# Reworked load schedule, tail reduction, PSUM layout and output path of a full-batch column sum

A Trainium2 kernel in Tile, reviewed for correctness before it was run.

## The reference

~~~python
import numpy as np
def setup_inputs():
    batch, seq, dim = 32, 1024, 2048
    return {
        "grad_output": np.random.randn(batch, seq, dim).astype(np.float32),
    }
def reference(grad_output: np.ndarray) -> np.ndarray:
    return np.sum(grad_output, axis=(0, 1)).astype(np.float32)
import numpy as _np_drawn
_drawn = setup_inputs
def setup_inputs():
    _np_drawn.random.seed(23049383)
    return _drawn()
~~~

## The kernel before

This version passed the check below.

~~~python
from contextlib import ExitStack
import concourse.bass as bass
import concourse.tile as tile
from concourse import bass_utils, mybir
from concourse._compat import with_exitstack
P = 128
SLOTS = 3
TILE = 8
TILES = 30
WIDE = 4
DIRECT = 13
LAST = (1, 1)
LOOPS = 9
LANES = 4
FILLER = 256
LEFT = ((0, 512, 1), (512, 512, 2), (1024, 512, 3))
RIGHT = ((1536, 256, 0), (1792, 256, 1))
@with_exitstack
def kernel_body(
    ctx: ExitStack,
    tc: tile.TileContext,
    grad_output: bass.AP,
    out: bass.AP,
):
    nc = tc.nc
    fp32 = mybir.dt.float32
    D = out.shape[-1]
    flat = grad_output.rearrange("b s d -> (b s) d")
    R = flat.shape[0]
    assert (1 + TILE * TILES + DIRECT + sum(LAST)) * P == R
    assert TILES == SLOTS * (LOOPS + 1) and (DIRECT - 1) % LANES == 0
    const_pool = ctx.enter_context(tc.tile_pool(name="const", bufs=1))
    psum_pool = ctx.enter_context(tc.tile_pool(name="psum", bufs=1, space=bass.MemoryType.PSUM))
    ring = const_pool.tile([P, SLOTS * TILE * D], fp32)
    head = const_pool.tile([P, D], fp32)
    ones = const_pool.tile([P, 1], fp32)
    warm = const_pool.tile([1, 1], fp32)
    res = head[0:1, :]
    psum = psum_pool.tile([P, 6 * 512], fp32)
    one, vec, end, used, mm, cp, done = (
        tc.alloc_semaphore(n) for n in ("one", "vec", "end", "used", "mm", "cp", "done")
    )
    head_in = tc.alloc_semaphore("head")
    slot_in = [tc.alloc_semaphore(f"slot{s}") for s in range(SLOTS)]
    row_in = [tc.alloc_semaphore(f"row{j}") for j in range(LANES + 1)]
    last_in = [tc.alloc_semaphore(f"last{i}") for i in range(2 * len(LAST))]
    def rows(at, m):
        return ring[:, at * D : (at + m) * D]
    at_row = 0
    loads = []
    def load(m, dst, lane, after=None, first=None, lo=0, hi=D):
        nonlocal at_row
        if first is None:
            first = at_row
            at_row += P * m
        src = flat[first : first + P * m].rearrange("(p m) d -> p m d", p=P)[:, :, lo:hi]
        loads.append((dst.rearrange("p (m d) -> p m d", m=m), src, lane, after))
    load(1, head[:], head_in)
    for k in range(TILES):
        s = k % SLOTS
        load(TILE, rows(s * TILE, TILE), slot_in[s], (vec, k - 2) if k >= SLOTS else None)
    load(1, rows(LANES, 1), row_in[LANES], (vec, TILES - 2))
    for i in range(DIRECT - 1):
        j = i % LANES
        load(1, rows(j, 1), row_in[j], (used, i - LANES + 1) if i >= LANES else (vec, TILES - 2))
    cut = RIGHT[0][0]
    final = []
    at = (SLOTS * TILE - WIDE) * D
    for lo, hi, pieces in ((0, cut, LEFT), (cut, D, RIGHT)):
        first = at_row
        for m in LAST:
            lane = last_in[len(final)]
            n = m * (hi - lo)
            load(m, ring[:, at : at + n], lane, (end, 1), first, lo, hi)
            final.append((at, m, lo, hi, pieces, lane))
            first += P * m
            at += n
    def issue(dst, src, lane, after):
        dma = nc.sync.dma_start(out=dst, in_=src)
        if after is not None:
            dma._wait_ge(*after)
        dma.then_inc(lane, 16)
    section = tc.tile_critical(no_gpsimd_drain=True)
    section.__enter__()
    for x in loads:
        issue(*x)
    nc.gpsimd.memset(ones[:], 1.0).then_inc(one, 1)
    def take(engine, lane):
        engine.wait_ge(lane, 16).then_inc(lane, -16)
    def vadd(at, other, n):
        return nc.vector.tensor_add(out=rows(at, n), in0=rows(at, n), in1=other)
    def settle():
        nc.vector.drain(fusable=False)
    def fold(at, n):
        return vadd(at, rows(at + n, n), n)
    def tile_sum(s):
        at, before = s * TILE, (s - 1) % SLOTS * TILE
        take(nc.vector, slot_in[s])
        settle()
        vadd(at, rows(before, WIDE), WIDE).then_inc(vec, 1)
        settle()
        return fold(at, WIDE)
    take(nc.vector, slot_in[0])
    fold(0, WIDE)
    nc.vector.wait_ge(head_in, 16)
    settle()
    vadd(0, head[:], 1)
    with nc.vector.Fori(0, LOOPS):
        for s in (1, 2, 0):
            tile_sum(s)
    tile_sum(1)
    tile_sum(2).then_inc(end, 1)
    at = (SLOTS - 1) * TILE
    settle()
    fold(at, 2)
    settle()
    fold(at, 1).then_inc(end, 1)
    sums = {}
    for b, (lo, n, g) in enumerate(LEFT + RIGHT):
        sums[lo] = psum[32 * g : 32 * g + 1, 512 * b : 512 * b + n]
    ready = {}
    def add(at, pieces, base=0, wait=None, used=None, start=False, stop=False):
        for lo, n, g in pieces:
            x = at + lo - base
            mat = nc.tensor.matmul(sums[lo], lhsT=ones[:], rhs=ring[:, x : x + n], start=start, stop=stop)
            if wait is not None:
                mat._wait_ge(*wait)
                wait = None
            if stop:
                mat.then_inc(mm, 1)
                ready[lo] = len(ready) + 1
        if used is not None:
            mat.then_inc(used, 1)
    nc.tensor.wait_ge(one, 1)
    add(LANES * D, LEFT + RIGHT, wait=(row_in[LANES], 16), start=True)
    with nc.tensor.Fori(0, (DIRECT - 1) // LANES):
        for j in range(LANES):
            take(nc.tensor, row_in[j])
            if FILLER:
                nc.tensor.matmul(
                    psum[0:1, 5 * 512 : 5 * 512 + FILLER], lhsT=ones[:], rhs=ring[:, j * D : j * D + FILLER], start=True, stop=True
                )
            add(j * D, LEFT + RIGHT, used=used)
    add((SLOTS - 1) * TILE * D, LEFT + RIGHT, wait=(end, 2))
    for f, (at, m, lo, hi, pieces, lane) in enumerate(final):
        for j in range(m):
            stop = f % len(LAST) == len(LAST) - 1 and j == m - 1
            add(at + j * (hi - lo), pieces, lo, wait=None if j else (lane, 16), stop=stop)
    nc.scalar.copy(out=warm[:], in_=ones[0:1, :])._wait_ge(one, 1)
    for k, (lo, n, g) in enumerate(LEFT + RIGHT):
        copy = nc.vector.tensor_copy if k % 2 else nc.scalar.copy
        copy(out=res[:, lo : lo + n], in_=sums[lo])._wait_ge(mm, ready[lo]).then_inc(cp, 1)
    nc.sync.dma_start(out=out[None, :], in_=res)._wait_ge(cp, len(ready)).then_inc(done, 16)
    section.__exit__(None, None, None)
    with tc.tile_critical(no_gpsimd_drain=True):
        nc.sync.wait_ge(done, 16)
_INS = ['grad_output']
_OUTS = [((2048,), 'float32')]
def kernel(**inputs):
    import numpy as _np
    import concourse.bacc as _bacc
    import concourse.tile as _tile
    from concourse import mybir as _mybir
    from concourse.bass_utils import run_bass_kernel_spmd as _run
    nc = _bacc.Bacc("TRN2", target_bir_lowering=False, num_devices=1)
    arrays, args = {}, []
    for name in _INS:
        a = _np.ascontiguousarray(inputs[name])
        if a.dtype.kind in "iu":
            a = a.astype(_np.int64)
        arrays[f"in_{name}_dram"] = a
        args.append(nc.dram_tensor(f"in_{name}_dram", a.shape, _mybir.dt.from_np(a.dtype), kind="ExternalInput").ap())
    for i, (shape, dtype) in enumerate(_OUTS):
        dt = _mybir.dt.from_np(_np.dtype(dtype))
        args.append(nc.dram_tensor(f"out_{i}_dram", shape, dt, kind="ExternalOutput").ap())
    with _tile.TileContext(nc) as tc:
        kernel_body(tc, *args)
    r = _run(nc, [arrays], core_ids=[0])
    got = tuple(r.results[0][f"out_{i}_dram"] for i in range(len(_OUTS)))
    return got[0]
~~~

## The change

The kernel sums a 32768 x 2048 fp32 matrix over its rows. It streams the rows through a three-slot SBUF ring, folds the tiles on the vector engine, and collapses partitions with matmuls against a ones column. The change starts the first row load ahead of the critical section, begins the ring with a four-row tile, and shrinks the running sum step by step (3, 2, 1 rows) over the last three tiles. It packs the five partial results into two PSUM banks by quadrant, so that one scalar copy and one vector copy evacuate them and two DMAs store the result.

~~~diff
--- before.py
+++ after.py
@@ -5,17 +5,18 @@
 from concourse._compat import with_exitstack
 P = 128
 SLOTS = 3
 TILE = 8
+FIRST = 4
 TILES = 30
 WIDE = 4
-DIRECT = 13
-LAST = (1, 1)
+SINGLES = 9
+LAST = 2
 LOOPS = 9
 LANES = 4
 FILLER = 256
-LEFT = ((0, 512, 1), (512, 512, 2), (1024, 512, 3))
-RIGHT = ((1536, 256, 0), (1792, 256, 1))
+LEFT = ((0, 512, 0), (512, 512, 1), (1024, 512, 2))
+RIGHT = ((1536, 256, 2), (1792, 256, 3))
 @with_exitstack
 def kernel_body(
     ctx: ExitStack,
     tc: tile.TileContext,
@@ -26,25 +27,23 @@
     fp32 = mybir.dt.float32
     D = out.shape[-1]
     flat = grad_output.rearrange("b s d -> (b s) d")
     R = flat.shape[0]
-    assert (1 + TILE * TILES + DIRECT + sum(LAST)) * P == R
-    assert TILES == SLOTS * (LOOPS + 1) and (DIRECT - 1) % LANES == 0
+    assert (1 + FIRST + TILE * TILES + SINGLES + LAST) * P == R
+    assert TILES == SLOTS * (LOOPS + 1) and SINGLES % LANES == 1
     const_pool = ctx.enter_context(tc.tile_pool(name="const", bufs=1))
     psum_pool = ctx.enter_context(tc.tile_pool(name="psum", bufs=1, space=bass.MemoryType.PSUM))
     ring = const_pool.tile([P, SLOTS * TILE * D], fp32)
     head = const_pool.tile([P, D], fp32)
     ones = const_pool.tile([P, 1], fp32)
     warm = const_pool.tile([1, 1], fp32)
-    res = head[0:1, :]
-    psum = psum_pool.tile([P, 6 * 512], fp32)
-    one, vec, end, used, mm, cp, done = (
-        tc.alloc_semaphore(n) for n in ("one", "vec", "end", "used", "mm", "cp", "done")
-    )
-    head_in = tc.alloc_semaphore("head")
+    seen = const_pool.tile([1, 1], fp32)
+    psum = psum_pool.tile([P, 3 * 512], fp32)
+    names = ("one", "zero", "vec", "step", "used", "mm", "left", "right", "done")
+    one, zero, vec, step, used, mm, left, right, done = (tc.alloc_semaphore(n) for n in names)
     slot_in = [tc.alloc_semaphore(f"slot{s}") for s in range(SLOTS)]
     row_in = [tc.alloc_semaphore(f"row{j}") for j in range(LANES + 1)]
-    last_in = [tc.alloc_semaphore(f"last{i}") for i in range(2 * len(LAST))]
+    last_in = [tc.alloc_semaphore(f"last{i}") for i in range(2 * LAST)]
     def rows(at, m):
         return ring[:, at * D : (at + m) * D]
     at_row = 0
     loads = []
@@ -54,107 +53,124 @@
             first = at_row
             at_row += P * m
         src = flat[first : first + P * m].rearrange("(p m) d -> p m d", p=P)[:, :, lo:hi]
         loads.append((dst.rearrange("p (m d) -> p m d", m=m), src, lane, after))
-    load(1, head[:], head_in)
+    head_load = nc.sync.dma_start(out=head[:], in_=flat[:P]).ins
+    at_row = P
+    load(FIRST, rows(0, FIRST), slot_in[0])
     for k in range(TILES):
-        s = k % SLOTS
-        load(TILE, rows(s * TILE, TILE), slot_in[s], (vec, k - 2) if k >= SLOTS else None)
-    load(1, rows(LANES, 1), row_in[LANES], (vec, TILES - 2))
-    for i in range(DIRECT - 1):
-        j = i % LANES
-        load(1, rows(j, 1), row_in[j], (used, i - LANES + 1) if i >= LANES else (vec, TILES - 2))
+        s = (k + 1) % SLOTS
+        load(TILE, rows(s * TILE, TILE), slot_in[s], (vec, k - 1) if k > 1 else None)
+    free = (vec, TILES - 1)
+    at = TILE
+    single_at = [at + LANES] + [at + j for j in range(LANES)]
+    for i in range(SINGLES):
+        j = 0 if i == 0 else 1 + (i - 1) % LANES
+        load(1, rows(single_at[j], 1), row_in[j], (used, i - LANES) if i > LANES else free)
+    at = (TILE + LANES + 1) * D
+    final = []
     cut = RIGHT[0][0]
-    final = []
-    at = (SLOTS * TILE - WIDE) * D
     for lo, hi, pieces in ((0, cut, LEFT), (cut, D, RIGHT)):
-        first = at_row
-        for m in LAST:
+        for j in range(LAST):
+            n = hi - lo
             lane = last_in[len(final)]
-            n = m * (hi - lo)
-            load(m, ring[:, at : at + n], lane, (end, 1), first, lo, hi)
-            final.append((at, m, lo, hi, pieces, lane))
-            first += P * m
+            load(1, ring[:, at : at + n], lane, free, at_row + j * P, lo, hi)
+            final.append((at, lo, pieces, lane, j == LAST - 1))
             at += n
-    def issue(dst, src, lane, after):
+    nc.vector.tensor_copy(out=seen[:], in_=head[0:1, 0:1])
+    section = tc.tile_critical(no_gpsimd_drain=True)
+    inner = section.__enter__()
+    tc.declare_no_dep(inner, head_load, reason="the vector engine, which alone reads the row, has waited for it")
+    for dst, src, lane, after in loads:
         dma = nc.sync.dma_start(out=dst, in_=src)
         if after is not None:
             dma._wait_ge(*after)
         dma.then_inc(lane, 16)
-    section = tc.tile_critical(no_gpsimd_drain=True)
-    section.__enter__()
-    for x in loads:
-        issue(*x)
     nc.gpsimd.memset(ones[:], 1.0).then_inc(one, 1)
     def take(engine, lane):
         engine.wait_ge(lane, 16).then_inc(lane, -16)
+    def settle():
+        nc.vector.drain(fusable=False)
     def vadd(at, other, n):
         return nc.vector.tensor_add(out=rows(at, n), in0=rows(at, n), in1=other)
-    def settle():
-        nc.vector.drain(fusable=False)
-    def fold(at, n):
-        return vadd(at, rows(at + n, n), n)
-    def tile_sum(s):
-        at, before = s * TILE, (s - 1) % SLOTS * TILE
-        take(nc.vector, slot_in[s])
-        settle()
-        vadd(at, rows(before, WIDE), WIDE).then_inc(vec, 1)
-        settle()
-        return fold(at, WIDE)
+    nc.vector.memset(psum[:, : 2 * 512], 0.0).then_inc(zero, 1)
     take(nc.vector, slot_in[0])
-    fold(0, WIDE)
-    nc.vector.wait_ge(head_in, 16)
-    settle()
     vadd(0, head[:], 1)
     with nc.vector.Fori(0, LOOPS):
         for s in (1, 2, 0):
-            tile_sum(s)
-    tile_sum(1)
-    tile_sum(2).then_inc(end, 1)
-    at = (SLOTS - 1) * TILE
+            at, before = s * TILE, (s - 1) % SLOTS * TILE
+            take(nc.vector, slot_in[s])
+            settle()
+            vadd(at, rows(before, WIDE), WIDE).then_inc(vec, 1)
+            settle()
+            vadd(at, rows(at + WIDE, WIDE), WIDE)
     settle()
-    fold(at, 2)
-    settle()
-    fold(at, 1).then_inc(end, 1)
+    n_vec, n_step = TILES - SLOTS, 0
+    height = WIDE
+    for s, to in ((1, 3), (2, 2), (0, 1)):
+        at, before = s * TILE, (s - 1) % SLOTS * TILE
+        take(nc.vector, slot_in[s])
+        add = vadd(at, rows(before, height), height).then_inc(vec, 1)
+        if n_step:
+            add._wait_ge(step, n_step)
+        n_vec += 1
+        after = (vec, n_vec)
+        height = TILE
+        while height > to:
+            n = min(height // 2, height - to)
+            height -= n
+            vadd(at, rows(at + height, n), n)._wait_ge(*after).then_inc(step, 1)
+            n_step += 1
+            after = (step, n_step)
+    summed = after
     sums = {}
-    for b, (lo, n, g) in enumerate(LEFT + RIGHT):
-        sums[lo] = psum[32 * g : 32 * g + 1, 512 * b : 512 * b + n]
-    ready = {}
-    def add(at, pieces, base=0, wait=None, used=None, start=False, stop=False):
+    for bank, pieces in enumerate((LEFT, RIGHT)):
+        for lo, n, g in pieces:
+            sums[lo] = psum[32 * g : 32 * g + 1, 512 * bank : 512 * bank + n]
+    n_mm = 0
+    def add(at, pieces, base=0, wait=None, start=False, stop=False):
+        nonlocal n_mm
         for lo, n, g in pieces:
             x = at + lo - base
             mat = nc.tensor.matmul(sums[lo], lhsT=ones[:], rhs=ring[:, x : x + n], start=start, stop=stop)
             if wait is not None:
                 mat._wait_ge(*wait)
                 wait = None
             if stop:
                 mat.then_inc(mm, 1)
-                ready[lo] = len(ready) + 1
-        if used is not None:
-            mat.then_inc(used, 1)
+                n_mm += 1
+        return mat
     nc.tensor.wait_ge(one, 1)
-    add(LANES * D, LEFT + RIGHT, wait=(row_in[LANES], 16), start=True)
-    with nc.tensor.Fori(0, (DIRECT - 1) // LANES):
-        for j in range(LANES):
-            take(nc.tensor, row_in[j])
+    nc.tensor.wait_ge(zero, 1)
+    add(single_at[0] * D, LEFT + RIGHT, wait=(row_in[0], 16), start=True)
+    with nc.tensor.Fori(0, (SINGLES - 1) // LANES):
+        for at, lane in zip(single_at[1:], row_in[1:]):
+            take(nc.tensor, lane)
             if FILLER:
                 nc.tensor.matmul(
-                    psum[0:1, 5 * 512 : 5 * 512 + FILLER], lhsT=ones[:], rhs=ring[:, j * D : j * D + FILLER], start=True, stop=True
+                    psum[96:97, 2 * 512 : 2 * 512 + FILLER], lhsT=ones[:], rhs=rows(at, 1)[:, :FILLER], start=True, stop=True
                 )
-            add(j * D, LEFT + RIGHT, used=used)
-    add((SLOTS - 1) * TILE * D, LEFT + RIGHT, wait=(end, 2))
-    for f, (at, m, lo, hi, pieces, lane) in enumerate(final):
-        for j in range(m):
-            stop = f % len(LAST) == len(LAST) - 1 and j == m - 1
-            add(at + j * (hi - lo), pieces, lo, wait=None if j else (lane, 16), stop=stop)
+            add(at * D, LEFT + RIGHT).then_inc(used, 1)
+    add(0, LEFT + RIGHT, wait=summed)
+    for at, lo, pieces, lane, stop in final:
+        add(at, pieces, lo, wait=(lane, 16), stop=stop)
     nc.scalar.copy(out=warm[:], in_=ones[0:1, :])._wait_ge(one, 1)
-    for k, (lo, n, g) in enumerate(LEFT + RIGHT):
-        copy = nc.vector.tensor_copy if k % 2 else nc.scalar.copy
-        copy(out=res[:, lo : lo + n], in_=sums[lo])._wait_ge(mm, ready[lo]).then_inc(cp, 1)
-    nc.sync.dma_start(out=out[None, :], in_=res)._wait_ge(cp, len(ready)).then_inc(done, 16)
+    parts = []
+    at = 2 * TILE * D
+    for bank, (pieces, copy, copied) in enumerate(((LEFT, nc.scalar.copy, left), (RIGHT, nc.vector.tensor_copy, right))):
+        n = pieces[0][1]
+        lo, hi = 32 * pieces[0][2], 32 * pieces[-1][2] + 32
+        ready = len(LEFT) if bank == 0 else n_mm
+        res = ring[lo:hi, at : at + n]
+        copy(out=res, in_=psum[lo:hi, 512 * bank : 512 * bank + n])._wait_ge(mm, ready).then_inc(copied, 1)
+        parts.append((pieces[0][0], n, len(pieces), ring[lo:hi:32, at : at + n], copied))
+        at += n
+    for lo, n, g, res, copied in parts:
+        dst = out[lo : lo + g * n].rearrange("(g n) -> g n", g=g)
+        nc.sync.dma_start(out=dst, in_=res)._wait_ge(copied, 1).then_inc(done, 16)
     section.__exit__(None, None, None)
     with tc.tile_critical(no_gpsimd_drain=True):
-        nc.sync.wait_ge(done, 16)
+        nc.sync.wait_ge(done, 32)
 _INS = ['grad_output']
 _OUTS = [((2048,), 'float32')]
 def kernel(**inputs):
     import numpy as _np
~~~

## The check

The check is the build for the chip, then a run in the instruction-level simulator with its race detector on. The run must end, and the outputs must be finite and agree with the reference within bounds. The ways it can end:

A. it passes
B. a data race: two accesses to the same memory (SBUF, PSUM or DRAM) that nothing orders, a PSUM bank conflict among them
C. a semaphore race: a wait that different increments can meet, or an increment or clear that is not ordered with a wait and can change what the wait sees
D. deadlock or hang: instructions wait on each other for ever, whether the build finds the cycle, the simulator stops, or the run times out
E. NaN or inf turns up in an output or on the way
F. wrong values: finite, but they differ from the reference by more than the check allows
G. a read of memory that was never written or still holds another tile's data, or an access out of bounds
H. the build refuses the kernel: no space, an operand or instruction that the hardware rules do not allow, or a check of the builder such as low-precision accumulation
I. the chip stops the program with an error

## The review, before the run

**Row coverage.** 1 + 4 + 240 + 9 + 2 = 256 groups of 128 rows, which is R. After the singles `at_row` is 254·128, and the last loads use `at_row + j * P`. Every row is read once.

**Ring slots.** Tile k goes to slot (k+1)%3 and waits for `vec` ≥ k-1. Increment number k-1 is the add that reads slot (k-2)%3, the same slot, and that slot's fold was drained earlier. Tile 2 overwrites the FIRST rows only after `vec` 1, the add that consumed them. `slot_in[0]` has 11 loads and 11 takes; slots 1 and 2 have 10 each. No reload can signal before the previous take.

**Tail.** The loop leaves `vec` at 27 and a `settle()` follows.
- Slot 1: `vec` 28, then steps 1 and 2 leave 3 rows.
- Slot 2: waits for step 2, gives `vec` 29, and steps 3 and 4 leave 2 rows.
- Slot 0: waits for step 4, gives `vec` 30, and steps 5 to 7 leave row 0.

Each add waits for its predecessor, so dropping the drains is safe. PE waits for (step, 7).

**Reuse of slot 1.** Singles sit in rows 8–12 and the last pieces in 13D–15D, all gated by `free = (vec, 29)`. That add waited for step 2, so rows 11–15 had been consumed; it reads rows 8–10 itself. Singles 5–8 wait for `used` 1–4, each raised by the last matmul that read the row. `row_in[1..4]` see two loads and two takes each.

**Deadlock.** SP issues in order. Of the loads, its `used` waits need only singles 0–4, which are already issued, and the final loads follow. No cycle was found.

**PSUM.** LEFT uses bank 0, quadrants 0–2. RIGHT uses bank 1, quadrants 2–3. The filler uses bank 2, quadrant 3, which nobody reads. The Trainium skill's PSUM page says a starting matmul clears bits over one bank times the quadrants it writes, so the five starts do not clear each other. A simulator that cleared the whole bank would give wrong sums.

The block copies read partitions no matmul wrote. `nc.vector.memset(psum[:, : 2 * 512], 0.0)` covers them, and PE waits for `zero` before its first matmul. ACT reads bank 0 after `mm` ≥ 3, when PE has only bank 1 left. DVE reads bank 1 after `mm` ≥ 5. There is no bank conflict.

**Output.** Results land in row 16 of the ring. The vector adds that read slot 2 finished before step 7, hence before `mm` 3. The two column ranges are disjoint. `ring[lo:hi:32, ...]` picks partitions 0, 32, 64 and then 64, 96. The stride is in dim 0 of a DMA operand, which is acceptable if the builder takes stepped slices. Two stores give `done` 32, which is the value waited for.

**SBUF.** The ring is 192 KiB and `head` 8 KiB, plus three tiny tiles, under about 208 KiB.

**Least trusted place.** `tc.declare_no_dep(inner, head_load, ...)` removes the tracked dependency on the head DMA of the section that holds `vadd(0, head[:], 1)`. The line `nc.vector.tensor_copy(out=seen[:], in_=head[0:1, 0:1])` waits for the DMA too and stands earlier in the vector queue. Both that copy and the section only read `head`, so no data dependency fixes their order.

If the scheduler put the ready section ahead of the copy, the copy's wait would not cover the add. The values would probably still be right, since the 4 MiB FIRST load follows the head load. The copy is traced first and has the higher priority, and the section is one atomic multi-engine unit, so program order on the vector queue is the likelier result. With that order, the copy's wait covers every later vector read of `head`.

Smaller build risks are the return value of `section.__enter__()`, `_wait_ge` chained after `then_inc`, and the memset over two banks.

**Numerics.** All fp32, with accumulation spread over partitions; no concern.

Chances: A 64%, B 17%, C 2%, D 3%, E 1%, F 4%, G 2%, H 6%, I 1%.

Forecast: A

## The result

The version passed the check.

## An earlier try

An earlier version of this change failed with a semaphore race:

~~~text
SemaphoreRace: DVE (I-214) increments semaphore 106:cp from 1 to 2 and is not ordered after SP (I-215)'s wait for it >= 1, which can be met by Activation (I-213) (incremented it to 1) and also by this update: on hardware the wait may pass after either.
~~~

From that version to this one:

~~~diff
--- before.py
+++ after.py
@@ -38,8 +38,8 @@
     warm = const_pool.tile([1, 1], fp32)
     seen = const_pool.tile([1, 1], fp32)
     psum = psum_pool.tile([P, 3 * 512], fp32)
-    names = ("one", "zero", "vec", "step", "used", "mm", "cp", "done")
-    one, zero, vec, step, used, mm, cp, done = (tc.alloc_semaphore(n) for n in names)
+    names = ("one", "zero", "vec", "step", "used", "mm", "left", "right", "done")
+    one, zero, vec, step, used, mm, left, right, done = (tc.alloc_semaphore(n) for n in names)
     slot_in = [tc.alloc_semaphore(f"slot{s}") for s in range(SLOTS)]
     row_in = [tc.alloc_semaphore(f"row{j}") for j in range(LANES + 1)]
     last_in = [tc.alloc_semaphore(f"last{i}") for i in range(2 * LAST)]
@@ -156,17 +156,17 @@
     nc.scalar.copy(out=warm[:], in_=ones[0:1, :])._wait_ge(one, 1)
     parts = []
     at = 2 * TILE * D
-    for bank, (pieces, copy) in enumerate(((LEFT, nc.scalar.copy), (RIGHT, nc.vector.tensor_copy))):
+    for bank, (pieces, copy, copied) in enumerate(((LEFT, nc.scalar.copy, left), (RIGHT, nc.vector.tensor_copy, right))):
         n = pieces[0][1]
         lo, hi = 32 * pieces[0][2], 32 * pieces[-1][2] + 32
         ready = len(LEFT) if bank == 0 else n_mm
         res = ring[lo:hi, at : at + n]
-        copy(out=res, in_=psum[lo:hi, 512 * bank : 512 * bank + n])._wait_ge(mm, ready).then_inc(cp, 1)
-        parts.append((pieces[0][0], n, len(pieces), ring[lo:hi:32, at : at + n]))
+        copy(out=res, in_=psum[lo:hi, 512 * bank : 512 * bank + n])._wait_ge(mm, ready).then_inc(copied, 1)
+        parts.append((pieces[0][0], n, len(pieces), ring[lo:hi:32, at : at + n], copied))
         at += n
-    for i, (lo, n, g, res) in enumerate(parts):
+    for lo, n, g, res, copied in parts:
         dst = out[lo : lo + g * n].rearrange("(g n) -> g n", g=g)
-        nc.sync.dma_start(out=dst, in_=res)._wait_ge(cp, i + 1).then_inc(done, 16)
+        nc.sync.dma_start(out=dst, in_=res)._wait_ge(copied, 1).then_inc(done, 16)
     section.__exit__(None, None, None)
     with tc.tile_critical(no_gpsimd_drain=True):
         nc.sync.wait_ge(done, 32)
~~~

## Why

**Output stores.** The earlier try decides this place. There both copies incremented one `cp`, and the stores waited with `_wait_ge(cp, i + 1)`. The scalar copy waits for `mm` 3 and the vector copy for `mm` 5. Nothing makes the scalar copy finish first, so `cp` ≥ 1 could be met by the vector copy alone. The first store could then have read the LEFT block before it was written. The detector reported that wait: "is not ordered after SP (I-215)'s wait for it >= 1".

The passing version gives each copy its own semaphore, `left` or `right`, and each store waits with `_wait_ge(copied, 1)`. Only one instruction can meet each wait. The kernel before the change also shared `cp` between the two engines, but it had one store that waited for `len(ready)`, the full count of 5. Splitting the store turned a wait for the total into a wait for a part. `done` is still shared by two DMAs and is safe, because its wait is for 32, the total. `mm` is waited on at 3 and at 5, but only PE increments it, in program order.

**Tail sums.** After the one `settle()` that follows the loop the drains are gone, so each later dependent add waits for a count. `add._wait_ge(step, n_step)` and `._wait_ge(*after)` link the chain: `vec` 28, `step` 1–2, `vec` 29, `step` 3–4, `vec` 30, `step` 5–7. The heights go 8→4→3, 8→4→2 and 8→4→2→1. PE reads row 0 only after `step` 7. A count one too low would let an add read rows whose writer is unfinished (not run).

**Slot 1 reuse.** `free = (vec, TILES - 1)` is `vec` 29. That add has waited for `step` 2, so the folds of rows 11–15 are done, and it reads rows 8–10 itself. Gating at 28 would let the singles overwrite rows still being folded (not run).

**PSUM.** Bank 0 holds LEFT in quadrants 0–2 and bank 1 holds RIGHT in quadrants 2–3. Each group's start clears only its own quadrant, and the filler goes to bank 2. The block copies read partitions that no matmul stores to. `nc.vector.memset(psum[:, : 2 * 512], 0.0)` fills them, and `nc.tensor.wait_ge(zero, 1)` keeps the memset ahead of the matmuls. Without the memset the copies would read memory never written (not run). At `mm` 3 PE has only RIGHT left, which is bank 1, so the scalar read of bank 0 meets no writer.

**Head row.** `tc.declare_no_dep(inner, head_load, ...)` drops the section's own dependency on the load. The line `nc.vector.tensor_copy(out=seen[:], in_=head[0:1, 0:1])` waits for the load and stands before the section on the vector queue, so its wait covers the section's vector reads of `head`. The check passed with the race detector on, which fits that order.

**Not settled.** No run leaves out the `seen` copy or places it after the section. No data dependency was found that forces Tile to keep that order in every build. The bounds of the value check are not shown.

## On a chip

The stores read SBUF with a partition step of 32 through `ring[lo:hi:32, at : at + n]`, and no chip run of that pattern is shown. The three starting matmuls in bank 0 rely on clearing per bank and quadrant, which the Trainium skill's PSUM page reports as measured on trn2. No timing on a chip is shown for this version.

## The review in hindsight

The forecast was right. What carried it was counting out the `vec` and `step` chain, checking the slot 1 reuse against `vec` 29, and closing the reads of unwritten PSUM with the memset and the `zero` wait. It also named the head row as the place where a tracked dependency is removed, which is fair.

It has one real gap. The output paragraph checks the row, the columns, the partition step and "`done` 32", but never the waits on `left` and `right`, the very place where the earlier try failed. A line was due there: two engines make the two copies, each store must wait for one particular copy, and `_wait_ge(copied, 1)` on separate semaphores is what allows that. Letter C got 2% without that step written down. The diff offered the hint, since the old shared `cp` with a wait for the full count was replaced by two semaphores.

## What to carry to other kernels

When one consumer that waited for a full count is split into several that wait for parts, list who can increment the semaphore. If two unordered engines can, a partial count does not say which one has finished, so give each producer its own semaphore. Where a count stays shared, check that the wait is for the total of all increments that can be outstanding, or that the increments are known to complete in a fixed order; DMAs issued from one engine need not complete in order. Where a declared absence of dependency removes a wait, find the instruction that still supplies it for each engine that touches the data, and check that it stands ahead of the access on that engine's queue.
